# Transformer layer with modulation, stick-breaking attention and gated feed-forward network

A Trainium2 kernel in Tile, and a series of changes to it. Each change is traced through the code, then its result is given.

The kernel runs one transformer layer over 2048 tokens of width 1024: modulated RMS norm, 16-head attention, output projection and a gated feed-forward network. Each product of the projections and of the feed-forward network is three matmuls in `mm3` on high and low F32R halves; in the splits printed here ScalarE copies the high half, and VectorE or GpSimd subtracts to make the low half. Both feed-forward matrix products use seven block products (`PRODUCTS` and `OUT_PRODUCTS`) in place of eight. The second walks 56 entries of `out_steps`: `a_load` brings a raw left operand into `hl[:, 1]`, `a_split` turns it in place into halves, and eleven `mm3` calls read it. Tile draws the semaphores and gives out the slots of the shared tags, while Python loops fix the order in which tiles of one tag are first written.

## The inputs

The reference program's inputs, by name, type and shape:

~~~text
x: float32 [1, 2048, 1024]
c: float32 [1, 1024]
ada_w: float32 [1, 1024, 6144]
ada_b: float32 [1, 6144]
norm_g: float32 [1, 4, 1024]
ffn_w_in: float32 [1, 1024, 5632]
ffn_w_out: float32 [1, 2816, 1024]
sb_w_qkv: float32 [1, 1024, 3072]
sb_w_o: float32 [1, 1024, 1024]
sg_w_in: float32 [0, 1024, 4096]
sg_ln_g: float32 [0, 2048]
sg_w_s: float32 [0, 8, 128, 128]
sg_bias: float32 [0, 8, 128]
sg_w_out: float32 [0, 2048, 1024]
sc_w_in: float32 [0, 1024, 3072]
sc_conv_w: float32 [0, 3, 1024]
sc_w_out: float32 [0, 1024, 1024]
cb_w_qkv: float32 [0, 1024, 3072]
cb_rel_bias: float32 [0, 16, 257]
cb_w_o: float32 [0, 1024, 1024]
~~~

## The kernel

This version passes the check below. Parts that the changes do not touch are left out, as marked.

~~~python
from contextlib import ExitStack
from itertools import count
import concourse.bass as bass
import concourse.tile as tile
from concourse import mybir
from concourse.masks import make_identity
from concourse._compat import with_exitstack
F32 = mybir.dt.float32
F32R = mybir.dt.float32r
AF = mybir.ActivationFunctionType
ALU = mybir.AluOpType
PSUM = bass.MemoryType.PSUM
DRAM = bass.MemoryType.DRAM
P = 128
D = 1024
S = 2048
KC = D // P
NH = 16
HD = 64
NPAIR = NH // 2
BT = 512
NB = S // BT
FF = 2816
FC = FF // P
EPS = 1e-6
QK_SCALE = HD ** -0.5
PARKED = (1, 0)
STEPS = [(p, b) for p in range(NPAIR) for b in range(NB)]
STEPS.insert(1, STEPS.pop(STEPS.index(PARKED)))
EARLY = STEPS[:2]
VGAP = 2
SLICES = [0, 3 * KC] + [3 * KC + VGAP] * (NPAIR * NB - 2)
AHEAD = 6 * KC + 6
DIAG_WEIGHT = 0.8
RATE = (sum(SLICES) - AHEAD) / (NPAIR * (48 + 32 * DIAG_WEIGHT) - 24 - 8 * DIAG_WEIGHT)
EAGER = 12
AQ = 256
BUFS = {
    "ht": 5, "whl": 4, "qt": 3, "kt": 7, "v": 7, "aT": 4, "qkn": 2, "wraw": 2,
    "tmp": 4, "w": 3, "a": 10,
}
ORDER_IN_SLOT = [
# ... lines 43 to 46 left out
LATE_FROM, LATE_STEP = 120, 2
SPLIT_FROM, SPLIT_STEP = 160, 4
WO_STEP = 3
OUT_BEFORE = 28
H2_STEP = 3
LAST_HELD = 16
HOW = ["aav", "avv", "avv", "avp"]
def f32(ap):
    return ap.bitcast(F32)
# ... lines 56 to 71 left out
):
    nc = tc.nc
    const = ctx.enter_context(tc.tile_pool(name="const", bufs=1))
    dram = ctx.enter_context(tc.tile_pool(name="dram", bufs=1, space=DRAM))
    begin = const.tile([P, BT + 1], F32, name="begin")
# ... lines 77 to 79 left out
    ones = const.tile([P, P], F32, name="ones")
    nc.vector.memset(ones, 1.0)
    mhalf = const.tile([P, 1], F32, name="mhalf")
    nc.vector.memset(mhalf, -0.5)
    g_eff = const.tile([P, 2, KC], F32, name="g_eff")
    shift = const.tile([P, 2, KC], F32, name="shift")
    c_act = const.tile([P, KC], F32, name="c_act")
    b_cols = const.tile([P, 4, KC], F32, name="b_cols")
    gc = const.tile([P, 2, KC], F32, name="gc")
    gate_rows = dram.tile([2, P, D], F32, name="gate_rows")
    q_park = dram.tile([P, 2, BT], F32, name="q_park")
    k_park = dram.tile([P, 2, BT], F32, name="k_park")
    v_park = dram.tile([P, 4, 2, 2, HD], F32, name="v_park")
    h_s = [dram.tile([P, KC, 2, BT], F32, name=f"h_s{b}") for b in range(NB)]
    o_s = [dram.tile([2, NPAIR, P, BT], F32, name=f"o_s{b}") for b in range(NB)]
    wo_s = [dram.tile([P, KC, 2, BT], F32, name=f"wo_s{half}") for half in range(2)]
    x1_s = dram.tile([S, D], F32, name="x1_s")
    h2_s = [dram.tile([P, KC, BT], F32, name=f"h2_s{b}") for b in range(NB)]
    h2_t = [dram.tile([P, 4, KC // 2, BT], F32, name=f"h2_t{s}") for s in range(NB // 2)]
    act_s = {
        (product, s): dram.tile([P, 4, FC // 2, P], F32, name=f"act_s{product}_{s}")
        for product in range(1, 8) for s in range(NB // 2)
    }
    def rms_scale(pool, src, tag, junk):
        ssq = pool.tile([P, 1], F32, name=f"{tag}_ssq", tag="rms_ssq", bufs=10)
        nc.scalar.activation(junk, src, AF.Square, accum_out=ssq)
        ms = pool.tile([P, 1], F32, name=f"{tag}_ms", tag="rms_ms", bufs=4)
        nc.vector.tensor_scalar(ms, ssq, 1.0 / D, EPS, op0=ALU.mult, op1=ALU.add)
        rstd = pool.tile([P, 1], F32, name=f"{tag}_rstd", tag="rms_rstd", bufs=4)
        nc.gpsimd.tensor_tensor(rstd, ms, mhalf, op=ALU.pow)
        return rstd
    def mm3(acc, lhs, rhs, first, last, **kw):
        nc.tensor.matmul(acc, lhs[0], rhs[0], start=first, stop=False, **kw)
        nc.tensor.matmul(acc, lhs[0], rhs[1], start=False, stop=False, **kw)
        nc.tensor.matmul(acc, lhs[1], rhs[0], start=False, stop=last, **kw)
    att = ctx.enter_context(tc.tile_pool(name="att", bufs=2))
    zps = ctx.enter_context(tc.tile_pool(name="zps", bufs=3, space=PSUM))
    tps = ctx.enter_context(tc.tile_pool(name="tps", bufs=2, space=PSUM))
    accps = ctx.enter_context(tc.tile_pool(name="accps", bufs=3, space=PSUM))
# ... lines 119 to 125 left out
    def load_weights(p, t, tag="wraw"):
        raw = att.tile([P, KC, P], F32, name=f"wr{p}_{t}", tag=tag, bufs=BUFS[tag])
        nc.sync.dma_start(raw, wqkv[p, t])
        raws[p, t] = raw
    def split_weights(p, t):
        raw = raws.pop((p, t))
        hl = att.tile([P, 2, KC, P], F32R, name=f"w{p}_{t}", tag="whl", bufs=BUFS["whl"])
        nc.scalar.copy(hl[:, 0], raw)
        nc.gpsimd.tensor_tensor(hl[:, 1], raw, f32(hl[:, 0]), op=ALU.subtract)
        weights[p, t] = hl[:, 0], hl[:, 1]
    def split_early(p, t, tags):
        raw = raws.pop((p, t))
        if len(tags) == 1:
            hl = att.tile([P, 2, KC, P], F32R, name=f"w{p}_{t}", tag=tags[0], bufs=BUFS[tags[0]])
            hi, lo = hl[:, 0], hl[:, 1]
        else:
            hi, lo = [
                att.tile([P, KC, P], F32R, name=f"w{p}_{t}_{j}", tag=tag, bufs=BUFS[tag])
# ... lines 144 to 148 left out
    def ada_load(seg, half, k0, n, tag, bufs):
        w = att.tile([P, n, BT], F32, name=f"aw{seg}_{half}_{k0}", tag=tag, bufs=bufs)
        nc.sync.dma_start(w, ada_w[seg - 2, half, :, k0 : k0 + n])
        return w
    def ada_add(acc, w, k0, i, first):
        k = k0 + i
        scale = c_act[:, k : k + 1]
        if first:
            nc.vector.tensor_scalar(acc, w[:, i], scale, None, op0=ALU.mult)
        else:
            nc.vector.scalar_tensor_tensor(acc, w[:, i], scale, acc, op0=ALU.mult, op1=ALU.add)
    def ada_cols(sums, ps, half):
        for j in range(4):
            k = half * 4 + j
            for n, acc in enumerate(sums):
                nc.tensor.matmul(
                    ps[:, k : k + 1], acc[:, j * P : (j + 1) * P], ones[:, 0:1],
                    start=n == 0, stop=n == len(sums) - 1,
                )
    def ada_done(seg, ps, which, ks=slice(0, KC)):
# ... lines 169 to 173 left out
        sc = att.tile([P, KC], F32, name=f"sc{which}_{ks.start}", tag="sc", bufs=1)[:, ks]
# ... lines 175 to 178 left out
    def late_modulation(segs, tag, n, ahead, waits, pool, ptag, acc_tag="tmp", rows_tag="wraw", settle=3):
        chunks = [(seg, half, k0) for seg in segs for half in range(2) for k0 in range(0, KC, n)]
        loaded = []
        def load():
            if len(loaded) < len(chunks):
                loaded.append(ada_load(*chunks[len(loaded)], n, tag, BUFS[tag]))
        for _ in range(ahead):
            load()
        for at, (seg, half, k0) in enumerate(chunks):
            if ahead == 0 or at == 0:
                if ahead == 0:
                    load()
                for _ in range(waits):
                    yield
            if k0 == 0:
                acc = att.tile([P, BT], F32, name=f"aacc{seg}_{half}", tag=acc_tag, bufs=BUFS[acc_tag])
            for i in range(n):
                ada_add(acc, loaded[at], k0, i, k0 + i == 0)
                yield
            if ahead:
                load()
            if k0 + n < KC:
                continue
            for _ in range(settle):
                yield
            ps = pool.tile([P, BT], F32, name=f"ap{seg}_{half}", tag=ptag)
            if seg in (2, 5):
                g = seg // 3
                rows = att.tile([P, 2, BT], F32, name=f"gr{g}_{half}", tag=rows_tag, bufs=BUFS[rows_tag])
                nc.sync.dma_start(rows, gate_consts[g : g + 1, half].to_broadcast((P, 2, BT)))
                nc.tensor.matmul(ps, ones, acc, start=True, stop=True)
                for _ in range(3):
                    yield
                nc.vector.tensor_tensor(rows[:, 0], ps, rows[:, 0], op=ALU.add)
                nc.vector.tensor_tensor(rows[:, 0], rows[:, 0], rows[:, 1], op=ALU.mult)
                nc.sync.dma_start(gate_rows[g, :, half * BT : (half + 1) * BT], rows[:, 0])
            else:
                ada_cols([acc], ps, half)
                yield
                sl = slice(4 * half, 4 * half + 4)
                ada_done(seg, ps[:, sl], 1, sl)
            yield
    x_tiles, x_norm, x_rstd = {}, {}, {}
    def x_load(b):
        for i in range(4):
            r0 = b * BT + i * P
            xt = att.tile([P, D], F32, name=f"x{b}_{i}", tag="v", bufs=BUFS["v"])
            nc.sync.dma_start(xt, x[r0 : r0 + P])
            x_tiles[b, i] = xt
    def x_square(b, i):
        xn = att.tile([P, D], F32, name=f"xn{b}_{i}", tag="kt", bufs=BUFS["kt"])
        x_norm[b, i] = xn
        x_rstd[b, i] = rms_scale(att, x_tiles[b, i], f"n0_{b}_{i}", junk=xn)
    def x_scale(b, i):
        nc.vector.tensor_scalar(
            x_norm[b, i], x_tiles.pop((b, i)), x_rstd.pop((b, i)), None, op0=ALU.mult
        )
    def x_turn(b, k):
        pt = tps.tile([P, BT], F32, name=f"xT{b}_{k}", tag="t")
# ... lines 238 to 242 left out
    def modulate(hl, pt, which, k, name, how="aap"):
        full = att.tile([P, BT], F32, name=name, tag="tmp", bufs=BUFS["tmp"])
# ... lines 245 to 255 left out
    def h_load(p, b):
        h = []
        for k2 in range(KC // 2):
            ht = att.tile([P, 2, 2, BT], F32R, name=f"ht{p}_{b}_{k2}", tag="ht", bufs=BUFS["ht"])
            nc.sync.dma_start(f32(ht), h_s[b][:, 2 * k2 : 2 * k2 + 2])
            h += [ht[:, 0], ht[:, 1]]
        return h
    norm_h, norm_tile = {0: []}, {}
    def first_norm(b, k):
        if b is None or k >= KC:
            return
        if k % 2 == 0:
            ht = att.tile([P, 2, 2, BT], F32R, name=f"ht0_{b}_{k // 2}", tag="ht", bufs=BUFS["ht"])
            norm_h.setdefault(b, []).extend([ht[:, 0], ht[:, 1]])
            norm_tile[b] = ht
        modulate(norm_h[b][k], x_turn(b, k), 0, k, f"hf{b}_{k}", HOW[b])
        if k % 2 == 1:
            nc.sync.dma_start(h_s[b][:, k - 1 : k + 1], f32(norm_tile[b]))
    waiting = []
    def unpark():
        p, b = PARKED
        kt = att.tile([P, 2, BT], F32R, name=f"kt{p}_{b}", tag="kt", bufs=BUFS["kt"])
# ... lines 278 to 282 left out
        qt = att.tile([P, 2, 2, BT], F32R, name=f"qt{p}_{b}", tag="qt", bufs=BUFS["qt"])
        for e in range(2):
            for half in range(2):
                nc.sync.dma_start(
                    f32(qt[half * HD : (half + 1) * HD, e]), q_park[e * HD : (e + 1) * HD]
                )
        v = att.tile([P, 4, 2, 2, HD], F32R, name=f"v{p}_{b}", tag="v", bufs=BUFS["v"])
        nc.sync.dma_start(f32(v), v_park)
        keys[p, b], queries[p, b], values[p, b] = kt, qt, v
    def project(at):
        p, b = STEPS[at]
        begun = (p, b) == (0, 0)
        early, parked = (p, b) in EARLY, (p, b) == PARKED
        nb = STEPS[at + 1][1] if at + 1 < len(STEPS) and STEPS[at + 1][0] == 0 else None
        if STEPS[at] == (PARKED[0], 1):
            unpark()
        h = norm_h[b] if p == 0 or parked else h_load(p, b)
        def product(t):
# ... lines 301 to 303 left out
            if parked and t == 1:
                acc = zps.tile([P, BT], F32, name=f"pj{p}_{b}_{t}", tag="z")
            else:
                acc = accps.tile([P, BT], F32, name=f"pj{p}_{b}_{t}", tag="acc")
            ahead = b == NB - 1 and p + 1 < NPAIR
            for k in range(KC):
                if t == 1:
# ... lines 311 to 318 left out
                if parked and (t, k) == (1, 6):
                    split_early(1, 2, ["whl"])
                if t == 0 and nb:
                    (x_square if k < 4 else x_scale)(nb, k % 4)
                if t == 2 and k in (2, 4, 6):
                    first_norm(nb, k // 2 - 1)
                if ahead and k == 0:
                    load_weights(p + 1, t)
                if ahead and k == 6:
                    split_weights(p + 1, t)
                mm3(acc, (w[0][:, k], w[1][:, k]), (h[k][:, 0], h[k][:, 1]), k == 0, k == KC - 1)
                yield
            return acc
        def split(acc, tag):
            hl = att.tile([P, 2, BT], F32R, name=f"{tag}n{p}_{b}", tag="qkn", bufs=BUFS["qkn"])
            nc.scalar.copy(hl[:, 0], acc)
            nc.vector.tensor_tensor(hl[:, 1], acc, f32(hl[:, 0]), op=ALU.subtract)
            return hl
        closing = (p, b) == (NPAIR - 1, NB - 1)
        if closing:
            wo_load(0, 0, "whl")
            wo_load(0, 1, "ht")
        n = split((yield from product(1)), "k")
        if closing:
            wo_load(0, 2, "whl")
        if parked:
            nc.sync.dma_start(k_park, f32(n))
        else:
            kt = att.tile([P, 2, BT], F32R, name=f"kt{p}_{b}", tag="kt", bufs=BUFS["kt"])
# ... lines 348 to 352 left out
            keys[p, b] = kt
        n = split((yield from product(0)), "q")
        if closing:
            wo_load(0, 3, "whl")
        if parked:
            nc.sync.dma_start(q_park, f32(n))
        else:
            qt = att.tile([P, 2, 2, BT], F32R, name=f"qt{p}_{b}", tag="qt", bufs=BUFS["qt"])
            for e in range(2):
                for half in range(2):
                    nc.sync.dma_start(
                        f32(qt[half * HD : (half + 1) * HD, e]), f32(n[e * HD : (e + 1) * HD])
                    )
            queries[p, b] = qt
        acc = yield from product(2)
        tag = "w" if early else "tmp"
        vT = att.tile([P, BT], F32, name=f"vT{p}_{b}", tag=tag, bufs=BUFS[tag])
        nc.scalar.copy(vT, acc)
        def values_turn():
            pool, ptag = (zps, "z") if early else (accps, "acc")
            pt = pool.tile([P, 4, 2, HD], F32, name=f"vt{p}_{b}", tag=ptag)
            for i in range(4):
# ... lines 375 to 377 left out
            v = att.tile([P, 4, 2, 2, HD], F32R, name=f"v{p}_{b}", tag="v", bufs=BUFS["v"])
# ... lines 379 to 384 left out
        if early:
            waiting.append(values_turn)
            return
        for _ in range(VGAP):
            yield
        values_turn()
    units = [
# ... lines 392 to 397 left out
    def projections():
        for at in range(len(STEPS)):
            yield from project(at)
    pending = projections()
    done = 0
# ... lines 403 to 410 left out
    def score(i, r):
# ... lines 412 to 415 left out
        z = zps.tile([P, BT], F32, name=f"z{i}_{r}", tag="z")
# ... lines 417 to 422 left out
    def sigmoids(i, r):
# ... lines 424 to 427 left out
        rest = att.tile([P, BT + 1], F32, name=f"w{i}_{r}", tag="w", bufs=BUFS["w"])
        a = att.tile([P, BT], F32, name=f"a{i}_{r}", tag="a", bufs=BUFS["a"])
# ... lines 430 to 436 left out
    def break_sticks(i, r):
# ... lines 438 to 450 left out
        if sc > 0:
            carries[r] = att.tile([P, 1], F32, name=f"c{i}_{r}", tag="carry", bufs=10)
# ... lines 453 to 456 left out
    def turn(i, j):
        p, e, qb, sc = units[i]
        rb0 = j if sc == qb else 0
        pt = tps.tile([P, BT], F32, name=f"t{i}_{j}", tag="t")
# ... lines 461 to 465 left out
    def split_high(i, j):
# ... lines 467 to 469 left out
        hl = att.tile([P, 2, BT], F32R, name=f"aT{i}_{j}", tag="aT", bufs=BUFS["aT"])
        nc.scalar.copy(hl[:, 0, t0:], pt[:, t0:])
        halves[i, j] = hl, t0
    def split_low(i, j):
        hl, t0 = halves[i, j]
        pt = turned.pop((i, j))
        nc.vector.tensor_tensor(
            hl[:, 1, t0:], pt[:, t0:], f32(hl[:, 0, t0:]), op=ALU.subtract
        )
    def weigh_values(i, j):
        p, e, qb, sc = units[i]
        hl, t0 = halves.pop((i, j))
        if sc == qb and j == 0:
            accs[p, e, qb] = accps.tile([P, BT], F32, name=f"o{p}_{e}_{qb}", tag="acc")
# ... lines 484 to 490 left out
        if sc == 0 and j == 3:
            o = att.tile([P, BT], F32, name=f"os{p}_{e}_{qb}", tag="tmp", bufs=BUFS["tmp"])
# ... lines 493 to 498 left out
    def ada_chunk(q, kh):
        tag = "ht" if (q, kh) == (1, 1) else "qt"
        w = att.tile([P, 2, KC // 2, AQ], F32, name=f"ac{q}_{kh}", tag=tag, bufs=BUFS[tag])
        nc.sync.dma_start(w, ada_first[q, kh])
        chunks[q, kh] = w
    def ada_sum(q, k):
        if k == 0:
            cols_ps[q] = zps.tile([P, BT], F32, name=f"acol{q}", tag="z")
            nc.vector.memset(cols_ps[q][:, :4], 0.0)
            piece_sums[q] = att.tile([P, 2, AQ], F32, name=f"asum{q}", tag="w", bufs=BUFS["w"])
# ... lines 509 to 513 left out
    COLUMNS = [(2 * seg + j, seg, slice(j * P, (j + 1) * P)) for seg in range(2) for j in range(2)]
    def ada_last(q):
        for n, seg, js in COLUMNS:
            nc.tensor.matmul(
                cols_ps[q][:, n : n + 1], chunks[q, 1][:, seg, 3, js], c_act[:, KC - 1 : KC],
                start=False, stop=False, skip_group_check=True,
            )
    def ada_rest(q):
        for n, seg, js in COLUMNS:
            nc.tensor.matmul(
                cols_ps[q][:, n : n + 1], piece_sums[q][:, seg, js], ones[:, 0:1],
                start=False, stop=n == 3, skip_group_check=True,
            )
    def ada_cols_done(q):
        ps, ms = cols_ps.pop(q), slice(2 * q, 2 * q + 2)
        nc.vector.tensor_tensor(shift[:, 0, ms], ps[:, 0:2], b_cols[:, 0, ms], op=ALU.add)
        sc = att.tile([P, KC], F32, name=f"sc0_{q}", tag="sc", bufs=1)[:, :2]
# ... lines 531 to 534 left out
    def scale_first(i):
        rstd = x_rstd.pop((0, i))
        nc.scalar.activation(x_norm[0, i], x_tiles.pop((0, i)), AF.Identity, scale=rstd)
    def weights_high(t):
        hl = att.tile([P, 2, KC, P], F32R, name=f"w0_{t}", tag="whl", bufs=BUFS["whl"])
        nc.scalar.copy(hl[:, 0], raws[0, t])
        weights[0, t] = hl[:, 0], hl[:, 1]
    def weights_low(t):
        hi, lo = weights[0, t]
        nc.vector.tensor_tensor(lo, raws.pop((0, t)), f32(hi), op=ALU.subtract)
    def first_products(m, ts=(1, 0, 2)):
        for t in ts:
            w = weights[0, t]
# ... lines 548 to 551 left out
    def full_high(m):
        if m % 2 == 0:
            ht = att.tile([P, 2, 2, BT], F32R, name=f"ht0_0_{m // 2}", tag="ht", bufs=BUFS["ht"])
            first_h.extend([ht[:, 0], ht[:, 1]])
            norm_tile[0] = ht
        full = att.tile([P, BT], F32, name=f"hf0_{m}", tag="tmp", bufs=BUFS["tmp"])
# ... lines 558 to 563 left out
    def low(m):
        hl = first_h[m]
        nc.vector.tensor_tensor(hl[:, 1], first_full.pop(m), f32(hl[:, 0]), op=ALU.subtract)
        if m % 2 == 1:
            stores.append((h_s[0][:, m - 1 : m + 1], f32(norm_tile[0])))
# ... lines 569 to 589 left out
    first_acc = {
        1: accps.tile([P, BT], F32, name="pj0_0_1", tag="acc"),
        0: accps.tile([P, BT], F32, name="pj0_0_0", tag="acc"),
        2: accps.tile([P, BT], F32, name="pj0_0_2", tag="acc"),
# ... lines 594 to 650 left out
    def after(slices, fn, *args):
        tasks.append((now + slices, next(serial), fn, args))
    beside = []
    def tick():
        nonlocal now
        now += 1
        for steps_left in list(beside):
            if next(steps_left, True):
                beside.remove(steps_left)
        while True:
            due = sorted(t for t in tasks if t[0] <= now)
            if not due:
                break
            tasks.remove(due[0])
            due[0][2](*due[0][3])
    banks = {"x": [(accps, "acc"), (accps, "acc"), (zps, "z"), (zps, "z")],
             "y": [(tps, "t"), (tps, "t"), (accps, "acc"), (zps, "z")]}
    def bank(side, i, name):
        pool, tag = banks[side][i]
        return pool.tile([P, BT], F32, name=name, tag=tag)
    HALVES = [slice(0, BT), slice(BT, D)]
    def mean_square(ssq, tag):
        ms = att.tile([P, 1], F32, name=f"{tag}_ms", tag="rms_ms", bufs=4)
        nc.vector.tensor_scalar(ms, ssq[0], 1.0 / D, EPS, op0=ALU.mult, op1=ALU.add)
        ms2 = att.tile([P, 1], F32, name=f"{tag}_ms2", tag="rms_ms2", bufs=4)
        nc.vector.scalar_tensor_tensor(ms2, ssq[1], 1.0 / D, ms, op0=ALU.mult, op1=ALU.add)
        rstd = att.tile([P, 1], F32, name=f"{tag}_rstd", tag="rms_rstd", bufs=4)
        nc.gpsimd.tensor_tensor(rstd, ms2, mhalf, op=ALU.pow)
        return rstd
    def sum_squares(src, tag):
        junk = att.tile([P, BT], F32, name=f"{tag}_junk", tag="tmp", bufs=BUFS["tmp"])
        ssq = att.tile([P, 1], F32, name=f"{tag}_ssq", tag="rms_ssq", bufs=10)
        nc.scalar.activation(junk, src, AF.Square, accum_out=ssq)
        return ssq
    x1_tiles, x1_norm, y_ps, y_gated, y_ssq, y_rstd = {}, {}, {}, {}, {}, {}
    def x1_load(b, i):
        r0 = b * BT + i * P
        xt = att.tile([P, D], F32, name=f"xr{b}_{i}", tag="aT", bufs=BUFS["aT"])
        nc.sync.dma_start(xt, x[r0 : r0 + P])
        x1_tiles[b, i] = xt
    def y_square(b, i, half):
        acc = y_ps.pop((b, i, half))
        y_ssq[b, i, half] = sum_squares(acc, f"y{b}_{i}_{half}")
        if (b, half) == (0, 0):
            if i % 2 == 0:
                y_held[i] = att.tile([P, 2, BT], F32, name=f"yh{i}", tag="wraw", bufs=BUFS["wraw"])
            t = y_held[i - i % 2][:, i % 2]
            nc.vector.tensor_copy(t, acc)
        else:
            t = att.tile([P, BT], F32, name=f"yt{b}_{i}_{half}", tag="a", bufs=BUFS["a"])
# ... lines 701 to 703 left out
    def y_gate(i):
        t = y_gated[0, i, 0]
        nc.vector.tensor_tensor(t, t, gate[0], op=ALU.mult)
    def y_norm(b, i):
        y_rstd[b, i] = mean_square([y_ssq.pop((b, i, h)) for h in range(2)], f"y{b}_{i}")
# ... lines 709 to 716 left out
    def x1_square(b, i):
        ssq = [sum_squares(x1_tiles[b, i][:, sl], f"x1{b}_{i}_{h}") for h, sl in enumerate(HALVES)]
        y_rstd[b, i] = mean_square(ssq, f"x1{b}_{i}")
    def x1_scale(b, i):
        rstd, x1 = y_rstd.pop((b, i)), x1_tiles.pop((b, i))
        for half, sl in enumerate(HALVES):
            n = att.tile([P, BT], F32, name=f"x1n{b}_{i}_{half}", tag="a", bufs=BUFS["a"])
            nc.vector.tensor_scalar(n, x1[:, sl], rstd, None, op0=ALU.mult)
            x1_norm[b, i, half] = n
    def h2_turn(b, k):
        pt = tps.tile([P, BT], F32, name=f"h2T{b}_{k}", tag="t")
# ... lines 728 to 732 left out
        full = att.tile([P, BT], F32, name=f"h2f{b}_{k}", tag="tmp", bufs=BUFS["tmp"])
# ... lines 734 to 738 left out
    def o_load(b, k):
        tag = "qt" if b else "wraw"
        parts = att.tile([P, 2, BT], F32, name=f"op{b}_{k}", tag=tag, bufs=BUFS[tag])
        nc.sync.dma_start(parts, o_s[b][:, k].rearrange("a p t -> p a t"))
        o_parts[b, k] = parts
    O_TAGS = [["kt"] * 3 + ["v"] * 3 + ["qkn"] * 2, ["kt"] * 4 + ["v"] * 4]
    def o_add(b, k):
        parts = o_parts.pop((b, k))
        o = att.tile([P, BT], F32, name=f"of{b}_{k}", tag="tmp", bufs=BUFS["tmp"])
        nc.vector.tensor_tensor(o, parts[:, 0], parts[:, 1], op=ALU.add)
        o_sum[b, k] = o
    def o_prep(b, k):
        o = o_sum.pop((b, k))
        tag = O_TAGS[b % 2][k]
        hl = att.tile([P, 2, BT], F32R, name=f"ohl{b}_{k}", tag=tag, bufs=BUFS[tag])
# ... lines 754 to 757 left out
    def split_wo():
        for half, sl in enumerate(HALVES):
            for k in range(KC):
                raw = att.tile([P, BT], F32, name=f"wor{half}_{k}", tag="tmp", bufs=BUFS["tmp"])
                nc.sync.dma_start(raw, wo[k][:, sl])
                yield
                yield
                hl = att.tile([P, 2, BT], F32R, name=f"wos{half}_{k}", tag="qkn", bufs=BUFS["qkn"])
                nc.scalar.copy(hl[:, 0], raw)
                nc.gpsimd.tensor_tensor(hl[:, 1], raw, f32(hl[:, 0]), op=ALU.subtract)
                yield
                nc.sync.dma_start(wo_s[half][:, k], f32(hl))
                yield
    def wo_load(half, k2, tag):
        hl = att.tile([P, 2, 2, BT], F32R, name=f"wo{half}_{k2}", tag=tag, bufs=BUFS[tag])
        nc.sync.dma_start(f32(hl), wo_s[half][:, 2 * k2 : 2 * k2 + 2])
        w_o[half, 2 * k2], w_o[half, 2 * k2 + 1] = hl[:, 0], hl[:, 1]
    def lead_in(first, end):
        for n in range(first, end + 3):
# ... lines 777 to 780 left out
            if first <= n - 3 < end:
                o_prep(0, n - 3)
            yield
    def gate_load(which, tiles):
        for half, sl in enumerate(HALVES):
            tiles.append(att.tile([P, BT], F32, name=f"gate{which}_{half}", tag="w", bufs=BUFS["w"]))
            nc.sync.dma_start(tiles[half], gate_rows[which, :, sl])
    def out_projection(b):
# ... lines 789 to 791 left out
        for at, (i, half) in enumerate(tiles):
            y_ps[b, i, half] = bank("x", at % (4 if b else 2), f"y{b}_{i}_{half}")
            for k in range(KC):
                ts = slice(i * P, (i + 1) * P)
                mm3(
                    y_ps[b, i, half], (o_split[b, k][:, 0, ts], o_split[b, k][:, 1, ts]),
                    (w_o[half, k][:, 0], w_o[half, k][:, 1]), k == 0, k == KC - 1,
                )
                tick()
                beside_out(b, 8 * at + k)
                yield
            after(1, y_square, b, i, half)
            if half == 0:
# ... lines 805 to 814 left out
    def beside_out(b, n):
# ... lines 816 to 836 left out
        if b == NB - 1:
# ... lines 838 to 849 left out
            for product, add, split in ((1, 0, 33), (5, 34, 36), (6, 37, 41), (3, 40, 45), (7, 43, 0)):
                if n == add > 0:
                    left_add(0, product)
                if n == split > 0:
                    left_split(0, product)
    stages = {
        "score": score, "sig": sigmoids, "stick": break_sticks,
# ... lines 857 to 861 left out
    ahead_of_wo = lead_in(0, 6)
    lead_from = 4 * units.index((NPAIR - 1, 0, 1, 1))
    first_out = None
    project_to(AHEAD - EAGER)
    for s in range(4 * len(units) + last):
        if s % 4 == 0 and s // 4 < len(units):
            p, e, qb, sc = units[s // 4]
            at = STEPS.index((p, qb)) if (p, qb) != PARKED else STEPS.index((p, 1)) - 1
            project_to(sum(SLICES[: at + 1]) + 1)
        if s >= LATE_FROM and s % LATE_STEP == 0:
# ... lines 872 to 876 left out
        if done == sum(SLICES):
            if first_out is None:
                first_out = out_projection(0)
                for k2, tag in enumerate(("ht", "ht", "ht", "ht")):
                    wo_load(1, k2, tag)
                for step in ahead_of_wo:
                    pass
                ahead_of_wo = lead_in(6, KC)
            elif s < 4 * len(units):
                next(ahead_of_wo, None)
            if s == 4 * len(units):
                gate_load(0, gate)
            if s >= 4 * len(units) - OUT_BEFORE:
                for _ in range(1 if s < 4 * len(units) else 3):
                    next(first_out, None)
        for stage, delay in ORDER_IN_SLOT[s % 2]:
            if stage == "proj":
                i = min(s // 4, len(units) - 1)
                weight += DIAG_WEIGHT if units[i][2] == units[i][3] else 1.0
                project_to(AHEAD - max(0, EAGER - 1 - s) + weight * RATE)
            elif 0 <= s - delay < 4 * len(units):
                stages[stage](*divmod(s - delay, 4))
    H4 = KC // 2
    PRODUCTS = [1, 5, 6, 3, 7, 2, 4]
    PAIRS = [(1, 5), (6, 3), (7, 2), (4,)]
    RIGHT_TAGS = [
        ("kt", "kt"), ("kt", "v"), ("v", "v"), ("qt",), ("qt",), ("qt",),
        ("kt", "kt"), ("kt", "kt"), ("v", "v"), ("v", "v"),
        ("whl",), ("whl",), ("whl",), ("whl",),
    ]
    sums_t = {}
    def sums_load(s, kt):
        if s == 0:
            t = att.tile([P, 4, BT], F32, name=f"ts{s}_{kt}", tag="qt", bufs=BUFS["qt"])
            for j in range(2):
                nc.sync.dma_start(
                    t[:, 2 * j : 2 * j + 2],
                    h2_s[2 * s + j].rearrange("p (h k) t -> p k h t", h=2)[:, kt],
                )
            sums_t[s, kt] = [t[:, i] for i in range(4)]
            return
        sums_t[s, kt] = []
        for j in range(2):
            t = att.tile([P, 2, BT], F32, name=f"ts{s}_{kt}_{j}", tag="aT", bufs=BUFS["aT"])
            nc.sync.dma_start(t, h2_s[2 * s + j].rearrange("p (h k) t -> p k h t", h=2)[:, kt])
            sums_t[s, kt] += [t[:, 0], t[:, 1]]
# ... lines 923 to 929 left out
    def sums_store(s, kt):
        for i, t in enumerate(sums_t.pop((s, kt))):
            nc.sync.dma_start(h2_t[s][:, i, kt], t)
# ... lines 933 to 939 left out
    def right_alloc(s, m):
        tags = RIGHT_TAGS[m]
        if len(tags) == 2:
            right_parts[s, m] = [
                att.tile([P, 2, BT], F32R, name=f"r{s}_{m}_{j}", tag=t, bufs=BUFS[t])
                for j, t in enumerate(tags)
            ]
        else:
            t = att.tile([P, 2, 2, BT], F32R, name=f"r{s}_{m}", tag=tags[0], bufs=BUFS[tags[0]])
            right_parts[s, m] = [t[:, 0], t[:, 1]]
    def right_load(s, m):
        product, k2 = PRODUCTS[m // 2], m % 2
        src = right_source(s, product, k2)
        right_alloc(s, m)
        for j, hl in enumerate(right_parts[s, m]):
            nc.sync.dma_start(f32(hl[:, 1]), src[:, j])
    def right_split(s, m):
        product, k2 = PRODUCTS[m // 2], m % 2
        for j, hl in enumerate(right_parts.pop((s, m))):
            raw = f32(hl[:, 1])
            nc.scalar.copy(hl[:, 0], raw)
            nc.vector.tensor_tensor(hl[:, 1], raw, f32(hl[:, 0]), op=ALU.subtract)
            right[s, product, 2 * k2 + j] = hl
    groups = [(s, f if s == 0 else FC - 1 - f) for s in range(NB // 2) for f in range(FC)]
    left_raw, left_sum, left_pair, left = {}, {}, {}, {}
    def left_load(n):
        for t, tag in enumerate(("wraw", "qkn")):
            raw = att.tile([P, KC, P], F32, name=f"wi{n}_{t}", tag=tag, bufs=BUFS[tag])
            nc.sync.dma_start(raw, win[groups[n][1], :, t])
            left_raw[n, t] = raw
    def left_add(n, product):
        g, u = left_raw[n, 0], left_raw[n, 1]
        g_lo, g_hi, u_lo, u_hi = g[:, :H4], g[:, H4:], u[:, :H4], u[:, H4:]
        a, b, op = {
            5: lambda: (u_lo, u_hi, ALU.add),
            6: lambda: (left_sum[n, 5], g_lo, ALU.subtract),
            3: lambda: (g_hi, left_sum[n, 6], ALU.subtract),
            7: lambda: (g_lo, u_lo, ALU.subtract),
        }[product]()
        t = att.tile([P, H4, P], F32, name=f"ls{n}_{product}", tag="tmp", bufs=BUFS["tmp"])
        nc.vector.tensor_tensor(t, a, b, op=op)
        left_sum[n, product] = t
    def left_split(n, product):
        pair = next(i for i, ps in enumerate(PAIRS) if product in ps)
        j = PAIRS[pair].index(product)
        if j == 0:
            tag = "whl" if (n, pair) == (0, 0) else "ht"
            left_pair[n, pair] = att.tile(
                [P, 2, 2, H4, P], F32R, name=f"l{n}_{pair}", tag=tag, bufs=BUFS[tag]
            )
        hl = left_pair[n, pair][:, j]
        g, u = left_raw[n, 0], left_raw[n, 1]
        src = {1: g[:, :H4], 2: g[:, H4:], 4: u[:, H4:]}.get(product)
        if src is None:
            src = left_sum.get((n, product))
        nc.scalar.copy(hl[:, 0], src)
        nc.vector.tensor_tensor(hl[:, 1], src, f32(hl[:, 0]), op=ALU.subtract)
        left[n, product] = hl
    GO = FC // 2
    OUT_PRODUCTS = [1, 2, 5, 6, 4, 7, 3]
    out_steps = [(at, s, i) for at in range(7) for s in range(NB // 2) for i in range(4)]
    NSTEP = len(out_steps) // 7
    GQ = 8
    left_out, right_out, chain, out_raw, totals, totals_at = {}, {}, {}, {}, {}, {}
    def a_load(m):
        at, s, i = out_steps[m]
        src = act_s[OUT_PRODUCTS[at], s][:, i]
        parts = [
            att.tile([P, 2, n, P], F32R, name=f"ol{m}_{t}", tag=t, bufs=BUFS[t])
            for t, n in (("qt", GQ), ("aT", GO - GQ))
        ]
        nc.sync.dma_start(f32(parts[0][:, 1]), src[:, :GQ])
        nc.sync.dma_start(f32(parts[1][:, 1]), src[:, GQ:])
        left_out[m] = parts
    def a_split(m):
        for hl in left_out[m]:
            nc.scalar.copy(hl[:, 0], f32(hl[:, 1]))
            nc.gpsimd.tensor_tensor(hl[:, 1], f32(hl[:, 1]), f32(hl[:, 0]), op=ALU.subtract)
    def block(which):
        return "eo".index(which[0]), "cd".index(which[1])
    def b_load(at, g, which):
        par, half = block(which)
        raw = att.tile([P, BT], F32, name=f"br{at}_{g}", tag="a", bufs=BUFS["a"])
        nc.sync.dma_start(raw, wout[half, g, :, par])
        out_raw[at, g] = raw
    def chain_tile(version, g):
        if g < 8 and g % 2 == 0:
            tag = ("wraw", "qkn")[g // 2 % 2]
            t = att.tile([P, 2, BT], F32, name=f"ch{version}_{g}", tag=tag, bufs=BUFS[tag])
            chain[g], chain[g + 1] = t[:, 0], t[:, 1]
        elif g >= 8:
            chain[g] = att.tile([P, BT], F32, name=f"ch{version}_{g}", tag="tmp", bufs=BUFS["tmp"])
    def chain_load(version, g, which):
        chain_tile(version, g)
        par, half = block(which)
        nc.sync.dma_start(chain[g], wout[half, g, :, par])
    def chain_make(at, g):
        raw = out_raw.pop((at, g))
        a, b = (raw, chain[g]) if OUT_PRODUCTS[at] in (6, 4) else (chain[g], raw)
        nc.vector.tensor_tensor(chain[g], a, b, op=ALU.subtract)
    def b_split(at, g):
        src = out_raw.pop((at, g)) if OUT_PRODUCTS[at] in (1, 2) else chain[g]
        tag = "kt" if (at * GO + g) % 14 < 7 else "v"
        hl = att.tile([P, 2, BT], F32R, name=f"b{at}_{g}", tag=tag, bufs=BUFS[tag])
        nc.scalar.copy(hl[:, 0], src)
        nc.vector.tensor_tensor(hl[:, 1], src, f32(hl[:, 0]), op=ALU.subtract)
        right_out[at, g] = hl
# ... lines 1047 to 1050 left out
    def keep(src, name, tag):
        t = att.tile([P, BT], F32, name=name, tag=tag, bufs=BUFS[tag])
        nc.scalar.copy(t, src)
        return t
    def put_act(product, s, f, src):
        nc.sync.dma_start(act_s[product, s][:, :, f // 2], src.rearrange("p (i t) -> p i t", i=4))
    acts = {}
    def act_sum(s, f, name):
# ... lines 1059 to 1064 left out
        else:
            t = att.tile([P, BT], F32, name=f"{name}_{s}_{f}", tag="a", bufs=BUFS["a"])
        nc.gpsimd.tensor_tensor(t, acts[a], acts[b], op=op)
        acts[name] = t
    def act_put(s, f, product, name):
        put_act(product, s, f, acts[name])
    def act_done(s, f, full, one):
        which = "eo"[f % 2]
        acts["0" + which], acts["1" + which] = full, one
        if f % 2 == 0:
            after(3, act_put, s, f, 1, "0e")
        else:
            after(3, act_put, s, f, 2, "0o")
            after(4, act_put, s, f, 4, "1o")
        if f % 2 == s:
            return
        for slices, name, product in ((12, "S1", 5), (14, "S3", 7), (16, "S2", 6), (20, "S4", 3)):
            after(slices, act_sum, s, f, name)
            after(slices + 4, act_put, s, f, product, name)
    got = {}
    def taken(n, product, banks_of):
# ... lines 1086 to 1100 left out
        elif product == 2:
# ... lines 1102 to 1104 left out
            gate1, up1 = got.pop((n, 6)), got.pop((n, 5))
            tag = "a" if n else "aT"
            one = att.tile([P, BT], F32, name=f"one{n}", tag=tag, bufs=BUFS[tag])
            nc.gpsimd.tensor_tensor(one, gate1, up1, op=ALU.mult)
# ... lines 1109 to 1113 left out
    ADD_AT = {0: 5, 5: 6, 8: 3, 11: 7}
    SPLIT_AT = {2: 1, 5: 5, 10: 6, 13: 3, 18: 7, 20: 2, 26: 4}
    FIRST_AT = {
        0: [("r", 6)], 2: [("r", 7)], 3: [("l", 7)], 5: [("r", 8)], 7: [("l", 2)], 8: [("r", 9)],
        9: [("load", 13)], 11: [("l", 4)], 15: [("r", 13)],
    }
    first_do = {"l": left_split, "r": right_split, "load": right_load}
    for m in range(6, 10):
        right_load(0, m)
    B_FIRST = {3: 0, 4: 1, 5: 2, 7: 7, 8: 8, 9: 9, 12: 3, 14: 4, 16: 5, 18: 6, 20: 10}
    for n, (s, f) in enumerate(groups):
        banks_of = [bank("x", at, f"s{at}_{n}") for at in (n % 2, 2, 3)]
        if n == FC + 3:
            beside.append(late_modulation((5,), "aT", 2, 1, 8, accps, "acc", "aT", "aT", settle=10))
        for at, product in enumerate(PRODUCTS):
            acc = banks_of[{1: 0, 6: 0, 7: 0, 4: 0, 5: 1, 3: 1, 2: 2}[product]]
            for k in range(H4):
                hl, r = left[n - (n == FC), product], right[s, product, k]
                mm3(acc, (hl[:, 0, k], hl[:, 1, k]), (r[:, 0], r[:, 1]),
                    k == 0 and product in (1, 5, 2), k == H4 - 1, skip_group_check=True)
                tick()
                t = 4 * at + k
                for what, which in FIRST_AT.get(t, []) if n == 0 else []:
                    first_do[what](0, which)
                if t == 3 and n + 2 < len(groups) and n + 2 != FC:
                    left_load(n + 2)
                if n + 1 < len(groups) and n + 1 != FC:
                    if t in ADD_AT:
                        left_add(n + 1, ADD_AT[t])
                    if t in SPLIT_AT:
                        left_split(n + 1, SPLIT_AT[t])
# ... lines 1145 to 1152 left out
                if n in (FC - 1, FC):
                    at_next = t + 4 * len(PRODUCTS) * (n - FC + 1)
                    for m in range(14):
                        if at_next == 5 + 11 * m // 4:
                            right_load(1, m)
                        if at_next == 10 + 11 * m // 4:
                            right_split(1, m)
                if n + 1 == len(groups):
# ... lines 1161 to 1164 left out
                    if t in (9, 13, 15):
                        a_load((9, 13, 15).index(t))
                    if t == 20:
                        a_split(0)
            after(1, taken, n, product, banks_of)
    x1_half, end_ssq, end_rstd = {}, {}, {}
    def take(m, acc):
        at, s, i = out_steps[m]
        product = OUT_PRODUCTS[at]
        if product == 1:
            tag = "ht" if 4 * s + i < 5 else "whl"
            totals[s, i] = att.tile([P, 4, BT], F32, name=f"tot{s}_{i}", tag=tag, bufs=BUFS[tag])
            nc.scalar.copy(totals[s, i][:, 0], acc)
            return
        t = totals[s, i]
        for to, add in {
            2: [(1, 0)], 5: [(2, 0)], 6: [(0, 0), (2, 2)], 4: [(0, 0)], 7: [(0, 0), (3, 2)], 3: [(2, 2)],
        }[product]:
            nc.vector.tensor_tensor(t[:, to], acc, t[:, add], op=ALU.add)
    ROW = {0: (1, 2), 1: (0, 3)}
    def end_square(s, i, j, half):
        junk = att.tile([P, BT], F32, name=f"ej{s}_{i}_{j}_{half}", tag="a", bufs=BUFS["a"])
        ssq = att.tile([P, 1], F32, name=f"es{s}_{i}_{j}_{half}", tag="rms_ssq", bufs=10)
# ... lines 1188 to 1191 left out
    def end_norm(s, i, j):
        end_rstd[s, i, j] = mean_square([end_ssq.pop((s, i, j, h)) for h in range(2)], f"e{s}_{i}_{j}")
    def x1_reload(s, i, j):
        r0 = (2 * s + j) * BT + i * P
        for half, sl in enumerate(HALVES):
            t = att.tile([P, BT], F32, name=f"xe{s}_{i}_{j}_{half}", tag="a", bufs=BUFS["a"])
            nc.sync.dma_start(t, x1_s[r0 : r0 + P, sl])
            x1_half[s, i, j, half] = t
# ... lines 1200 to 1207 left out
    OUT_RAW = {1: "ec", 2: "oc"}
    SUM_OF = {5: ("ed", "ec"), 6: (None, "od"), 4: (None, "oc"), 7: ("od", "ed"), 3: ("od", None)}
    def b_events(at):
# ... lines 1211 to 1214 left out
        if product in OUT_RAW:
            for g in range(GO):
                if g < 3:
                    yield 5, 2 * g, (b_load, nxt, g, OUT_RAW[product])
                else:
                    yield 6, g - 2, (b_load, nxt, g, OUT_RAW[product])
        else:
            base, other = SUM_OF[product]
            for g in range(GO):
                step, at_slice = 2 + g // 3, 3 * (g % 3) + 1
                if base:
                    yield step, at_slice, (chain_load, nxt, g, base)
                if other:
                    yield step, at_slice, (b_load, nxt, g, other)
                    yield step + 1, at_slice, (chain_make, nxt, g)
        for g in range(GO):
            if g < 3:
                yield 6, 3 * g + 1, (b_split, nxt, g)
            else:
                yield 7, g - 2, (b_split, nxt, g)
    events = {}
    for at in range(7):
        for step, at_slice, what in b_events(at):
            events.setdefault((at * NSTEP + step, at_slice), []).append(what)
    after(20, gate_load, 1, gate2)
    for m, (at, s, i) in enumerate(out_steps):
        product = OUT_PRODUCTS[at]
        acc = bank("y", m % 4, f"o{m}")
        for g in range(GO):
            part, at_part = (0, g) if g < GQ else (1, g - GQ)
            hl, r = left_out[m][part][:, :, at_part], right_out[at, g]
            mm3(acc, (hl[:, 0], hl[:, 1]), (r[:, 0], r[:, 1]), g == 0, g == GO - 1)
            tick()
            if g == 0 and m >= 1 and m + 2 < len(out_steps):
                a_load(m + 2)
            if g == 0 and m + 1 < len(out_steps):
                a_split(m + 1)
# ... lines 1252 to 1268 left out
def kernel(**inputs):
# ... lines 1270 to 1276 left out
    laid = {
# ... lines 1278 to 1285 left out
        "wo": get("sb_w_o")[0].reshape(KC, P, D),
        "win": get("ffn_w_in")[0].reshape(KC, P, 2, FC, P).transpose(3, 1, 2, 0, 4),
        "wout": get("ffn_w_out")[0].reshape(FC // 2, 2, P, 2, BT).transpose(3, 0, 2, 1, 4),
    }
    nc = bacc.Bacc("TRN2", target_bir_lowering=False, num_devices=1, dynamic_dma_scratch_size=1024)
    arrays, args = {}, []
    for name, a in laid.items():
        a = np.ascontiguousarray(a)
        arrays[f"in_{name}"] = a
        args.append(
            nc.dram_tensor(f"in_{name}", a.shape, mybir.dt.from_np(a.dtype), kind="ExternalInput").ap()
        )
    args.append(nc.dram_tensor("out", (S, D), F32, kind="ExternalOutput").ap())
# ... lines 1299 to 1303 left out
~~~

## The check

Each version is built for the chip and then run in the instruction-level simulator with its race detector on. The run must end, and the outputs must be finite and agree with the reference within bounds. A version can fail by a data race (a PSUM bank conflict among them), a semaphore race, a deadlock, NaN or inf, wrong values, a read of memory that it has not written, or a refusal by the build. The simulator fills memory that was never written with NaN and refuses most reads of bytes that still belong to an earlier tile. Tile gives a tile its slot at its first write; tiles of one tag take their slots in the order in which the code first writes them, while other ready work may be reordered; a deadlock over slots is found when the kernel is built.

## Change 1, to the kernel above

~~~diff
--- before.py
+++ after.py
@@ -1164,8 +1164,8 @@
                         b_split(0, B_FIRST[t - 5])
                     if t in (9, 13, 15):
                         a_load((9, 13, 15).index(t))
-                    if t == 20:
-                        a_split(0)
+                    if t in (20, 24):
+                        a_split((20, 24).index(t))
             after(1, taken, n, product, banks_of)
     x1_half, end_ssq, end_rstd = {}, {}, {}
     def take(m, acc):
~~~

The change calls `a_split(1)` at `t == 24` of the last group, in addition to `a_split(0)` at `t == 20`, and leaves the calls in the `out_steps` loop as they are. Two things are to be checked: whether `a_split` runs exactly once on each `left_out[m]`, whose `hl[:, 1]` it overwrites, and whether the `qt` and `aT` tiles of `a_load(1)` get their slots before that call.

`a_load(1)` puts raw values into `hl[:, 1]` of both parts. `a_split` then works in place: `nc.scalar.copy(hl[:, 0], f32(hl[:, 1]))` makes the rounded high half, and the GpSimd subtraction overwrites `hl[:, 1]` with the remainder. It pops nothing from `left_out`. The new line calls `a_split(1)` at `t == 24`, and `if g == 0 and m + 1 < len(out_steps):` calls it again at `m == 0`. The second run copies the remainder into `hl[:, 0]`, so the high part is lost before step 1's eleven `mm3` calls.

Step 1 is product 1 with `s == 0`, `i == 1`. `take` copies its accumulator to `totals[0, 1][:, 0]`, and products 2, 5 and 7 carry it into the other three quarters. By `r0 = (2 * s + j) * BT + i * P` these are rows 128 to 255 and 640 to 767.

The three `qt` slots hold `r1_3`, `r1_4` and `r1_5`, last read at t = 7, 9 and 11; the loads stand at 9, 13 and 15. `aT` has four slots for three parts. The loads are in order; the values are wrong.

Verdict: it gives wrong values.

Result: the version gave wrong values.

~~~text
output 0 (1, 2048, 1024): relative error 6.608e-02 (under 2e-2 is asked for); farthest at (0, 232, 396): -0.48814284801483154 for 1.427322506904602
~~~

## Change 2, to the kernel above

~~~diff
--- before.py
+++ after.py
@@ -176,7 +176,7 @@
         nc.vector.scalar_tensor_tensor(
             g_eff[:, which, ks], sc, 1.0, gc[:, which, ks], op0=ALU.add, op1=ALU.mult
         )
-    def late_modulation(segs, tag, n, ahead, waits, pool, ptag, acc_tag="tmp", rows_tag="wraw", settle=3):
+    def late_modulation(segs, tag, n, ahead, waits, pool, ptag, acc_tag="tmp", rows_tag="wraw", settle=3, pace=1):
         chunks = [(seg, half, k0) for seg in segs for half in range(2) for k0 in range(0, KC, n)]
         loaded = []
         def load():
@@ -194,7 +194,8 @@
                 acc = att.tile([P, BT], F32, name=f"aacc{seg}_{half}", tag=acc_tag, bufs=BUFS[acc_tag])
             for i in range(n):
                 ada_add(acc, loaded[at], k0, i, k0 + i == 0)
-                yield
+                for _ in range(pace):
+                    yield
             if ahead:
                 load()
             if k0 + n < KC:
@@ -907,7 +908,8 @@
     sums_t = {}
     def sums_load(s, kt):
         if s == 0:
-            t = att.tile([P, 4, BT], F32, name=f"ts{s}_{kt}", tag="qt", bufs=BUFS["qt"])
+            tag = "qt" if kt < 3 else "whl"
+            t = att.tile([P, 4, BT], F32, name=f"ts{s}_{kt}", tag=tag, bufs=BUFS[tag])
             for j in range(2):
                 nc.sync.dma_start(
                     t[:, 2 * j : 2 * j + 2],
@@ -1113,6 +1115,8 @@
             act_done(s, f, full, got.pop((n, "one")))
     ADD_AT = {0: 5, 5: 6, 8: 3, 11: 7}
     SPLIT_AT = {2: 1, 5: 5, 10: 6, 13: 3, 18: 7, 20: 2, 26: 4}
+    ADD_LATE = {10: 5, 14: 6, 16: 3, 19: 7}
+    SPLIT_LATE = {11: 1, 13: 5, 16: 6, 18: 3, 21: 7, 23: 2, 26: 4}
     FIRST_AT = {
         0: [("r", 6)], 2: [("r", 7)], 3: [("l", 7)], 5: [("r", 8)], 7: [("l", 2)], 8: [("r", 9)],
         9: [("load", 13)], 11: [("l", 4)], 15: [("r", 13)],
@@ -1123,8 +1127,8 @@
     B_FIRST = {3: 0, 4: 1, 5: 2, 7: 7, 8: 8, 9: 9, 12: 3, 14: 4, 16: 5, 18: 6, 20: 10}
     for n, (s, f) in enumerate(groups):
         banks_of = [bank("x", at, f"s{at}_{n}") for at in (n % 2, 2, 3)]
-        if n == FC + 3:
-            beside.append(late_modulation((5,), "aT", 2, 1, 8, accps, "acc", "aT", "aT", settle=10))
+        if n == FC + 4:
+            beside.append(late_modulation((5,), "aT", 2, 1, 8, accps, "acc", "aT", "aT", settle=10, pace=3))
         for at, product in enumerate(PRODUCTS):
             acc = banks_of[{1: 0, 6: 0, 7: 0, 4: 0, 5: 1, 3: 1, 2: 2}[product]]
             for k in range(H4):
@@ -1138,10 +1142,11 @@
                 if t == 3 and n + 2 < len(groups) and n + 2 != FC:
                     left_load(n + 2)
                 if n + 1 < len(groups) and n + 1 != FC:
-                    if t in ADD_AT:
-                        left_add(n + 1, ADD_AT[t])
-                    if t in SPLIT_AT:
-                        left_split(n + 1, SPLIT_AT[t])
+                    add_at, split_at = (ADD_LATE, SPLIT_LATE) if n == FC else (ADD_AT, SPLIT_AT)
+                    if t in add_at:
+                        left_add(n + 1, add_at[t])
+                    if t in split_at:
+                        left_split(n + 1, split_at[t])
                 if s == 0 and 4 <= f < 4 + 2 * H4:
                     kt, second = divmod(f - 4, 2)
                     if t == 5 and not second:
@@ -1153,9 +1158,9 @@
                 if n in (FC - 1, FC):
                     at_next = t + 4 * len(PRODUCTS) * (n - FC + 1)
                     for m in range(14):
-                        if at_next == 5 + 11 * m // 4:
+                        if at_next == 3 + 12 * m // 5:
                             right_load(1, m)
-                        if at_next == 10 + 11 * m // 4:
+                        if at_next == 9 + 12 * m // 5:
                             right_split(1, m)
                 if n + 1 == len(groups):
                     if t in B_FIRST:
@@ -1247,8 +1252,8 @@
             tick()
             if g == 0 and m >= 1 and m + 2 < len(out_steps):
                 a_load(m + 2)
-            if g == 0 and m + 1 < len(out_steps):
-                a_split(m + 1)
+            if g == GO - 2 and m + 2 < len(out_steps):
+                a_split(m + 2)
             for what in events.pop((m, g), []):
                 what[0](*what[1:])
             if g == 1 and product == 3:
~~~

The change slows and delays the last `late_modulation`, moves the fourth `sums_load(0, kt)` tile to tag `whl`, retimes the second half's first operands, and has the `out_steps` loop call `a_split(m + 2)`. Two things are to be checked: whether `ts0_3` gets a `whl` slot without a circular wait on that tag's other tiles, and whether every `left_out[m]` is split exactly once before its matmuls.

`whl` has four slots. `wo_load` puts `wo0_0`, `wo0_2` and `wo0_3` there, and the projections have read their weight tiles for the last time before the output projection starts. That leaves a fourth slot. The calls of `sums_load` stand in lines left out; if `ts0_3` is the next `whl` tile, ahead of `l0_0`, it takes that slot and waits for no `w_o` tile, so no circle forms.

Only `a_split` writes `hl[:, 0]` of a `left_out` part. `a_split(0)` stands at `t == 20` of the last group. The loop calls `a_split(m + 2)` at `g == GO - 2` for m from 0 to 53, which covers indices 2 to 55. That is 55 splits for 56 steps: index 1 belongs to neither.

`a_load(1)` therefore fills only the second 4 KiB of the 8 KiB `ol1_qt`. The three `qt` slots come free from `r1_3`, `r1_4` and `r1_5` in that order, so this tile takes the slot of `r1_4`. At `m == 1`, `g == 0`, the first matmul of `mm3` reads `hl[:, 0]`, bytes that still belong to `r1_4`, and the simulator refuses it. A chip would multiply stale numbers.

Verdict: it reads memory that it has not written, or goes out of bounds.

Result: the version read memory that it had not written, or went out of bounds.

~~~text
RuntimeError: Attempt to read data for sbuf tensor ol1_qt_26303 (id: 4137) accessed memory that's potentially conflicting with
  - r1_4_23134 (line 950, id: 3768)
~~~

## Change 3, to the kernel above

~~~diff
--- before.py
+++ after.py
@@ -1247,8 +1247,8 @@
             tick()
             if g == 0 and m >= 1 and m + 2 < len(out_steps):
                 a_load(m + 2)
-            if g == 0 and m + 1 < len(out_steps):
-                a_split(m + 1)
+            if g == GO - 2 and m + 2 < len(out_steps):
+                a_split(m + 2)
             for what in events.pop((m, g), []):
                 what[0](*what[1:])
             if g == 1 and product == 3:
~~~

The change replaces the `out_steps` loop's `a_split(m + 1)` at `g == 0` with `a_split(m + 2)` at `g == GO - 2`, leaving the calls before the loop as they are. Two things are to be checked: whether every `left_out[m]` is split exactly once before the `mm3` calls that read it, and whether `a_load(m + 2)` always precedes its split with free `qt` and `aT` slots.

`out_steps` has 7 * 2 * 4 = 56 entries. Before the loop stand `a_load` of 0, 1 and 2 at t = 9, 13 and 15, and one split, `a_split(0)` at `t == 20`. Inside the loop the first call, at `m == 0`, is now `a_split(2)`, and the last, at `m == 53`, is `a_split(55)`. No line calls `a_split(1)`.

For step 1 only the DMA into `hl[:, 1]` has run. `ol1_qt` is 8 KiB per partition, and its first 4 KiB, `hl[:, 0]`, has no writer. Group 43 last reads `r1_3`, `r1_4` and `r1_5` at t = 7, 9 and 11, so `ol0_qt`, `ol1_qt` and `ol2_qt` inherit the three `qt` slots in that order. At `m == 1`, `g == 0`, `mm3` starts with `lhs[0]`, which is `hl[:, 0]`: those bytes still belong to `r1_4`, and the read is refused. A chip would use that stale data as the high half.

Loads do precede their splits: `a_load(m + 2)` is at `g == 0`, its split at `g == 9`. Three `qt` slots hold steps m, m + 1 and m + 2, and `aT` has four.

Verdict: it reads memory that it has not written, or goes out of bounds.

Result: the version read memory that it had not written, or went out of bounds.

~~~text
RuntimeError: Attempt to read data for sbuf tensor ol1_qt_26303 (id: 4137) accessed memory that's potentially conflicting with
  - r1_4_23152 (line 948, id: 3768)
~~~
